# A change to a kernel

A Trainium2 kernel in raw Bass. Each change is traced through the code before it is run; then its result is given, and at the end why.

## The inputs

From the reference program:

~~~python
D_MODEL = 1024
BATCH = 1
SEQ = 256
DEPTH = 2
DEC_BATCH = 1
DEC_SEQ = 1024
PAST_LEN = 256
GRID_W = 64
N_HEADS = 8
QK_NOPE = 64
QK_ROPE = 32
QK_DIM = QK_NOPE + QK_ROPE
V_HEAD = 64
Q_LORA = 384
KV_LORA = 256
CONV_CH = 512
CONV_K = 3
FNET_GROUPS = 4
N_EXPERTS = 16
EXPERT_FF = 512
CAPACITY_FACTOR = 2
ROPE_THETA = 10000.0
EPS = 1e-6
Q_BLOCK = 128
IN0_COLS = Q_LORA + KV_LORA + QK_ROPE + 3 * CONV_CH
MIX0_OUT = N_HEADS * V_HEAD + CONV_CH
kernel_name = 'hybrid_mla_shortconv_fnet_ec_diffusion_step'
_drawn_inputs = setup_inputs
def setup_inputs(seed: int = 0) -> dict:
    key = jax.random.key(seed)
    ks = iter(jax.random.split(key, 40))
    f32 = jnp.float32
    def nrm(shape, scale):
        return jax.random.normal(next(ks), shape, f32) * scale
    def gain(n):
        return 1.0 + 0.05 * jax.random.normal(next(ks), (n,), f32)
    inp = {}
    inp['x_prompt'] = nrm((BATCH, SEQ, D_MODEL), 1.0)
    inp['x_sample'] = nrm((DEC_BATCH, DEC_SEQ, D_MODEL), 1.0)
    inp['c'] = nrm((DEC_BATCH, D_MODEL), 1.0)
    inp['cache_c_kv_l0'] = nrm((DEC_BATCH, PAST_LEN, KV_LORA), 1.0)
    inp['cache_k_rope_l0'] = nrm((DEC_BATCH, PAST_LEN, QK_ROPE), 1.0)
    inp['c_ctx'] = nrm((D_MODEL,), 1.0)
    inp['norm1_l0'] = gain(D_MODEL)
    inp['norm2_l0'] = gain(D_MODEL)
    inp['w_mod_l0'] = nrm((D_MODEL, 6 * D_MODEL), D_MODEL ** -0.5)
    inp['b_mod_l0'] = nrm((6 * D_MODEL,), 0.02)
    inp['w_in_l0'] = nrm((D_MODEL, IN0_COLS), D_MODEL ** -0.5)
    inp['q_a_norm_l0'] = gain(Q_LORA)
    inp['w_q_up_l0'] = nrm((Q_LORA, N_HEADS * QK_DIM), Q_LORA ** -0.5)
    inp['q_norm_l0'] = gain(QK_DIM)
    inp['kv_a_norm_l0'] = gain(KV_LORA)
    inp['w_kv_up_l0'] = nrm((KV_LORA, N_HEADS * (QK_NOPE + V_HEAD)), KV_LORA ** -0.5)
    inp['k_norm_l0'] = gain(QK_DIM)
    inp['conv_w_l0'] = nrm((CONV_K, CONV_CH), CONV_K ** -0.5)
    inp['w_o_l0'] = nrm((MIX0_OUT, D_MODEL), MIX0_OUT ** -0.5)
    inp['w_router_l0'] = nrm((D_MODEL, N_EXPERTS), D_MODEL ** -0.5)
    inp['w_gate_l0'] = nrm((N_EXPERTS, D_MODEL, EXPERT_FF), D_MODEL ** -0.5)
    inp['w_up_l0'] = nrm((N_EXPERTS, D_MODEL, EXPERT_FF), D_MODEL ** -0.5)
    inp['w_down_l0'] = nrm((N_EXPERTS, EXPERT_FF, D_MODEL), EXPERT_FF ** -0.5)
    inp['norm1_l1'] = gain(D_MODEL)
    inp['norm2_l1'] = gain(D_MODEL)
    inp['w_mod_l1'] = nrm((D_MODEL, 6 * D_MODEL), D_MODEL ** -0.5)
    inp['b_mod_l1'] = nrm((6 * D_MODEL,), 0.02)
    inp['w_f_l1'] = nrm((D_MODEL, D_MODEL), D_MODEL ** -0.5)
    inp['w_router_l1'] = nrm((D_MODEL, N_EXPERTS), D_MODEL ** -0.5)
    inp['w_gate_l1'] = nrm((N_EXPERTS, D_MODEL, EXPERT_FF), D_MODEL ** -0.5)
    inp['w_up_l1'] = nrm((N_EXPERTS, D_MODEL, EXPERT_FF), D_MODEL ** -0.5)
    inp['w_down_l1'] = nrm((N_EXPERTS, EXPERT_FF, D_MODEL), EXPERT_FF ** -0.5)
    return inp
def setup_inputs(seed=0):
    import zlib
    import numpy as np
    out = dict(_drawn_inputs(seed))
    spreads = {}
    factors = {'cache_c_kv_l0': 3.856,
     'cache_k_rope_l0': 6.15,
     'q_a_norm_l0': 5.23,
     'q_norm_l0': 8.0,
     'k_norm_l0': 7.612,
     'b_mod_l1': 2.693,
     'norm1_l1': 2.677,
     'norm2_l1': 3.282}
    for name, (base, spread) in spreads.items():
        noise = np.random.default_rng([zlib.crc32(name.encode()), seed]).standard_normal(out[name].shape)
        drawn = base * np.exp(spread * noise) if base else spread * noise
        out[name] = __import__('jax').numpy.asarray(drawn.astype(out[name].dtype))
    for name, factor in factors.items():
        out[name] = (out[name] * factor).astype(out[name].dtype)
    return out
~~~

## The kernel

This version passes the check below. Parts that the changes do not touch are left out, as marked.

~~~python
from contextlib import ExitStack, contextmanager
import numpy as np
import concourse.bass as bass
from concourse import mybir
F32 = mybir.dt.float32
F32R = mybir.dt.float32r
U32 = mybir.dt.uint32
ALU = mybir.AluOpType
ACT = mybir.ActivationFunctionType
AX = mybir.AxisListType
P = 128
D = 1024
# ... lines 13 to 36 left out
BANK = 512
# ... lines 38 to 66 left out
def wait(eng, sem, value):
    if not isinstance(value, int) or value > 0:
        eng.wait_ge(sem, value)
# ... lines 70 to 189 left out
def projections(nc, t, per, room):
    PAIR = 2 * P
    PAIRS = NT // 2
# ... lines 193 to 195 left out
    with Stage(nc, "proj") as s:
# ... lines 197 to 283 left out
        with nc.Block() as block:
# ... lines 285 to 492 left out
            def _(act):
# ... lines 494 to 505 left out
                def latents_kept(n):
                    for b, lo, hi in ((0, 0 if n < NT else QL // P, 4), (1, 4, 5)):
                        act.wait_ge(tp_full[b], tp_uses["lat", n] + 1)
                        act.activation(lat_t[:, lo:hi, :].rearrange("p j c -> p (j c)"),
                                       tp[b][:, (lo % 4) * P:(lo % 4 + hi - lo) * P], ACT.Copy).then_inc(tp_free[b], 1)
                def keys_values(n):
# ... lines 512 to 514 left out
                    ch.add(act.activation(dst[:, :, NOPE:QK], latents(n)[1].unsqueeze(1).broadcast_to([P, HEADS, ROPE]), ACT.Copy))
                    act.activation(dst[:, :, 0:NOPE], kv[:, :, 0:NOPE], ACT.Copy).then_inc(kv_kept, 1)
                    wait(act, v_stored, 16 * use)
                    act.activation(v_out[:].rearrange("p (h c) -> p h c", h=HEADS), kv[:, :, NOPE:NOPE + VH], ACT.Copy).then_inc(kv_kept, 1)
# ... lines 519 to 528 left out
                def queries_kept(n):
                    wait(act, q_stored, 16 * (n - PT))
                    dst = room.q_p[0:QK, n, :] if n < PT else q_out[:]
                    for b in range(2):
                        act.wait_ge(tp_full[b], tp_uses["q", n] + 1)
                        act.activation(dst[:, b * BANK:(b + 1) * BANK], tp[b][0:QK, :], ACT.Copy).then_inc(tp_free[b], 1)
                def u_copy(n):
                    act.wait_ge(u_full, n + 1)
                    wait(act, c_kept, n)
                    act.activation(u_sb[:].rearrange("p j c -> p (j c)"), cv[n % 2][:], ACT.Copy).then_inc(u_kept, 1)
                def b_copy(n):
# ... lines 540 to 542 left out
                    act.activation(gate_b[:, p % 2, half * JH:(half + 1) * JH, :], cv[n % 2][:].rearrange("p (j c) -> p j c", j=JH),
                                   ACT.Copy).then_inc(b_kept, 1)
# ... lines 545 to 727 left out
def attention(nc, t, per, room):
# ... lines 729 to 731 left out
    PAIRS = SLOTS_N // 2
    O_GROUPS = 2 + ST
    with Stage(nc, "attn") as s:
# ... lines 735 to 766 left out
        with nc.Block() as block:
# ... lines 768 to 887 left out
            def _(act):
# ... lines 889 to 899 left out
                def scale(n):
                    b = n % 2
                    act.wait_ge(inv_ready, n + 1)
                    for k, (lo, hi) in enumerate(((0, SEQ), (SEQ, 2 * SEQ)) if context(n) else ((0, BANK), (BANK, K))):
                        a = k if context(n) else 0
                        act.activation(pr[b][:, lo:hi], pr[b][:, lo:hi], ACT.Copy, scale=inv[b][:, a:a + 1]).then_inc(p_scaled, 1)
                def keep(n):
                    if not context(n):
# ... lines 908 to 910 left out
                        act.activation(pr_t[n % 4][:, lo:hi], sc[n % 2][:, lo:hi], ACT.Copy).then_inc(a_kept, 1)
                def out(p):
                    g = group(p)
                    if p == last_pair(g):
# ... lines 915 to 917 left out
                        act.activation(o_sb[g % 2][:], o_ps[:], ACT.Copy).then_inc(o_kept, 1)
# ... lines 919 to 974 left out
class Choice:
# ... lines 976 to 1056 left out
    def keep_bias(self, act):
        act.wait_ge(self.bias_full, 1)
        act.wait_ge(self.prepared, 3)
        act.activation(self.bias[0:NE, :], self.banks[0][0:NE, 0:2], ACT.Copy).then_inc(self.bias_kept, 1)
# ... lines 1061 to 1066 left out
    def keep_near(self, act):
        act.wait_ge(self.turned[0], 2)
        act.activation(self.aff[0:NE, :], self.banks[0][0:NE, 0:DEC // 2], ACT.Copy).then_inc(self.near_kept, 1)
# ... lines 1070 to 1186 left out
def output_and_choice(nc, t, per, room, weights):
    ORDER = list(range(PT, NT)) + list(range(PT))
    with Stage(nc, "mix0") as s:
# ... lines 1190 to 1223 left out
        with nc.Block() as block:
# ... lines 1225 to 1360 left out
            def _(act):
# ... lines 1362 to 1369 left out
                def turned(m):
# ... lines 1371 to 1374 left out
                    act.activation(xh_t[m % 2][:, KD // 2:KD, :].rearrange("p k c -> p (k c)"), tp[1][:], ACT.Copy).then_inc(a_kept, 1)
# ... lines 1376 to 1382 left out
                def scaled(m):
# ... lines 1384 to 1387 left out
                    act.activation(xh[u], y_t[u], ACT.Copy, scale=rt[u][:]).then_inc(xh_ready, 1)
                def turned_both(m):
                    u, count = tiles_routed(m - 2)
                    act.wait_ge(choice.lg_full[u], count)
                    for b, kept in ((0, v_kept), (1, a_kept)):
                        act.wait_ge(tp_full, 2 * m + b + 1)
                        act.activation(xh_t[m % 2][:, 4 * b:4 * b + 4, :].rearrange("p k c -> p (k c)"), tp[b][:], ACT.Copy).then_inc(kept, 1)
                def mixing_weights_kept(lo, hi):
                    for n in range(lo, hi):
# ... lines 1397 to 1399 left out
                        act.activation(stage[n % 4][0:rows, :], acc[0][0:rows, (n % 2) * BANK:(n % 2 + 1) * BANK], ACT.Copy).then_inc(w_kept, 1)
# ... lines 1401 to 1414 left out
                act.activation(stage[N_W % 4][:, 0:GW], acc[0][:, (N_W % 2) * BANK:(N_W % 2) * BANK + GW], ACT.Copy).then_inc(w_kept, 1)
# ... lines 1416 to 1484 left out
class Buffers:
# ... lines 1486 to 1502 left out
    def load_tables(self, sp, t):
# ... lines 1504 to 1508 left out
        for dst, cols in zip(self.edge_n, (slice(0, kp), slice(kp, kp + DEC // 2 + 1))):
# ... lines 1510 to 1806 left out
def fourier_and_choice(nc, t, per, weights):
    PAIRS = 1 + ST // 2
# ... lines 1809 to 1813 left out
    with Stage(nc, "mix1") as s:
# ... lines 1815 to 1829 left out
        scaled_parts = [[part("g0", (2 * u + m) * BANK, BANK) for m in range(2)] for u in range(2)]
# ... lines 1831 to 1847 left out
        eo = [[bank(2 * u + m) for m in range(2)] for u in range(2)]
# ... lines 1849 to 1851 left out
        scale_in, shift_in, gate_in = s.sem("scale_in"), s.sem("shift_in"), s.sem("gate_in")
        w_in = s.sem("w_in")
        ms_ready, roots_ready, edge_ready = s.sem("ms_ready"), s.sem("roots_ready"), s.sem("edge_ready")
        ends_full, ends_kept = s.sem("ends_full"), s.sem("ends_kept")
        ends = s.sb("ends", [P, 2, GROUPS])
        scale_ready, even_ready, odd_ready = s.sem("scale_ready"), s.sem("even_ready"), s.sem("odd_ready")
        full, kept = s.sem("full"), s.sem("kept")
        eo_full, eo_kept, y_ready = s.sem("eo_full"), s.sem("eo_kept"), s.sem("y_ready")
        square_ready, root_ready, xh_ready = s.sem("square_ready"), s.sem("root_ready"), s.sem("xh_ready")
        tp_full, v_kept, a_kept = s.sem("tp_full"), s.sem("v_kept"), s.sem("a_kept")
        y_out, xh_out, y_far, xh_far = s.sem("y_out"), s.sems("xh_out", 2), s.sem("y_far"), s.sems("xh_far", 2)
        a_chain, chain, p_chain = s.sem("a_chain"), s.sem("chain"), s.sem("p_chain")
        mid_copied, mid_ready, parts_copied, half_ready = s.sem("mid_copied"), s.sem("mid_ready"), s.sem("parts_copied"), s.sem("half_ready")
        def near(x, q):
            return x[0][0:P, :] if q == 0 else x[1][(q - 1) * P:q * P, :]
        def columns(x):
            x = x.rearrange("p (g c) -> p g c", g=GROUPS)
            return x[:, :, 1:HG], x[:, :, GW - 1:HG:-1], x[:, :, 0:1], x[:, :, HG:HG + 1]
        def channels(g):
            return slice(g * HG, (g + 1) * HG if g < GROUPS else CM)
        def latent_ends():
            c = [channels(g) for g in range(GROUPS)]
            yield [(p_t[:, g, KP + HS:KP + KS], slice(g, g + 1), [(h_even[1 + j][:, c[g]], cos_s[:, j, HS:KS]) for j in range(ST // 2)]
                    + [(edge[:, 1, c[g]], edge_n[1][:, HS:KS])]) for g in range(GROUPS)]
        def context_products():
            for g in range(GROUPS):
                c = channels(g)
                done = [(p_t[:, g, 0:KP], slice(0, KP), [(h_even[0][:, c], cos_p), (edge[:, 0, c], edge_n[0])]),
                        (q_t[:, g, 0:HP], slice(132, 132 + HP), [(h_odd[0][:, c], sin_p)])]
                if g == GROUPS - 1:
                    c = channels(GROUPS)
                    done.append((p_mid[:, 0:KP], slice(264, 264 + KP), [(h_even[0][:, c], cos_p), (edge[:, 0, c], edge_n[0])]))
                yield done
        MAIN = [(p_t[:, g, KP:KP + HS], slice(0, HS)) for g in range(GROUPS)] + [(q_t[:, g, HP:HP + HS], slice(0, HS)) for g in range(GROUPS)]
        N_MAIN, N_CONTEXT = len(MAIN), GROUPS
        N_FIRST = N_MAIN + 2
        MID_SPANS = [(0, HS // 4 + 1)] + [(q * HS // 4 + 1, (q + 1) * HS // 4 + 1) for q in range(1, 4)]
        N_UNITS = PAIRS + 1
        def halves_before(i):
            return 2 * i + (1 if i < PAIRS - 1 else 2)
        def middle_use(c):
            return 0 if c else halves_before(PAIRS - 1) - 1
        s.clear_ended()
        with nc.Block() as block:
            @block.sync
            def _(sp):
                def x_load(q):
                    sp.dma_start(x_a[:, q, :], near(t["x2"], q)).then_inc(x_in[q], 16)
                def scale_load(c):
                    sp.dma_start(scale[:, c, :], t["mod_rows"][c, D:2 * D].partition_broadcast(P)).then_inc(scale_in, 16)
                x_load(1)
                for c in range(2):
                    sp.dma_start(shift_rows[c], t["mod_rows"][c, 0:D].partition_broadcast(2)).then_inc(shift_in, 16)
                for q in range(2, PAIRS):
                    x_load(q)
                x_load(0)
                scale_load(0)
                for m in range(2):
                    sp.dma_start(w[m], t["w_f_mixed"][m].rearrange("g p e -> p g e")).then_inc(w_in, 16)
                sp.dma_start(w_mid[:], t["w_f_mid"]).then_inc(w_in, 16)
                choice.load(sp)
                sp.wait_ge(even_ready, PAIRS)
                sp.wait_ge(odd_ready, PAIRS)
                for c in (1, 0):
                    sp.dma_start(gate[:, c, :], t["mod_rows"][c, 2 * D:3 * D].partition_broadcast(P)).then_inc(gate_in, 16)
                for i, q in enumerate(ORDER):
                    sp.wait_ge(y_ready, i + 1)
                    if q == 0:
                        sp.wait_ge(half_ready, 2)
                    sp.dma_start(near(t["y"], q), x_a[:, q, :]).then_inc(y_out, 16)
                    sp.wait_ge(xh_ready, 2 * i + 1)
                    sp.dma_start(near(t["xh"], q), xh[i % 2][0]).then_inc(xh_out[i % 2], 16)
                sp.wait_ge(choice.lg_full[1], choice.routed(2, PT))
                weights.load(sp, 0)
                sp.wait_ge(y_out, 16 * PAIRS)
                for u in range(2):
                    sp.wait_ge(xh_out[u], 16 * ((PAIRS + 1 - u) // 2))
            @block.gpsimd
            def _(pool):
                for q in ORDER:
                    pool.indirect_dma_start(x_b[:, q, :], None, t["x2"][min(q, 1)], bass.IndirectOffsetOnAxis(partner[:, q:q + 1], 0)).then_inc(far_in[q], 16)
                ch = Chain(pool, p_chain)
                def context_middle():
                    pool.wait_ge(mid_copied, 4)
                    ch.link(pool.tensor_tensor(mid_rows[:, 0, :], mid_rows[:, 0, :], gate[0:1, 0, :], ALU.mult))
                    pool.tensor_tensor(mid_rows[:, 0, :], mid_rows[:, 0, :], x_b[0:1, 0, :], ALU.add).then_inc(mid_ready, 1)
                def context_half():
                    even, odd = scaled_parts[halves_before(PAIRS - 1) % 2]
                    e = slice(0, BANK)
                    a, b = x_a[:, 0, e], x_b[:, 0, e]
                    pool.wait_ge(parts_copied, 2)
                    ch.add(pool.tensor_tensor(even, even, gate[:, 0, e], ALU.mult))
                    ch.add(pool.tensor_tensor(odd, odd, gate[:, 0, e], ALU.mult))
                    pool.wait_ge(mid_ready, 1)
                    ch.settle()
                    ch.add(pool.tensor_tensor(a, a, even, ALU.add))
                    ch.add(pool.tensor_tensor(b, b, even, ALU.add))
                    ch.settle()
                    pool.tensor_tensor(a, a, odd, ALU.subtract).then_inc(half_ready, 1)
                    ch.link(pool.tensor_tensor(b, b, odd, ALU.add))
                    pool.tensor_copy(x_b[0:1, 0, e], mid_rows[:, 0, e]).then_inc(half_ready, 1)
                for i, q in enumerate(ORDER):
                    at = bass.IndirectOffsetOnAxis(partner[:, q:q + 1], 0)
                    if q == 0:
                        pool.wait_ge(gate_in, 32)
                        context_middle()
                        context_half()
                        pool.wait_ge(half_ready, 2)
                    pool.wait_ge(y_ready, i + 1)
                    pool.indirect_dma_start(t["y"][min(q, 1)], at, x_b[:, q, :], None).then_inc(y_far, 16)
                    pool.wait_ge(xh_ready, 2 * i + 2)
                    pool.indirect_dma_start(t["xh"][min(q, 1)], at, xh[i % 2][1], None).then_inc(xh_far[i % 2], 16)
                pool.wait_ge(y_far, 16 * PAIRS)
                for u in range(2):
                    pool.wait_ge(xh_far[u], 16 * ((PAIRS + 1 - u) // 2))
                    pool.wait_ge(xh_out[u], 16 * ((PAIRS + 1 - u) // 2))
                choice.fetch_first(pool, weights)
            @block.tensor
            def _(pe):
                def product(out, results):
                    for dst, cols, terms in results:
                        for m, (stationary, moving) in enumerate(terms):
                            last = pe.matmul(out[0:dst.shape[0], cols], stationary, moving, start=(m == 0), stop=(m == len(terms) - 1))
                    last.then_inc(full, 1)
                def middle(c, lo, hi):
                    use, k = middle_use(c), KP + HS if c else HP
                    wait(pe, eo_kept, use - 1)
                    for g in range(lo, hi):
                        for quarter in range(4):
                            e = slice(quarter * GW, (quarter + 1) * GW)
                            stationary, moving = (p_t[:, g, k:k + 1], w[0][:, g, e]) if g < GROUPS else (p_mid[:, k:k + 1], w_mid[:, e])
                            last = pe.matmul(eo[use % 2][0][32 * quarter:32 * quarter + 1, 0:GW], stationary, moving, start=(g == 0), stop=(g == GROUPS),
                                             skip_group_check=True)
                    if hi == GROUPS + 1:
                        last.then_inc(eo_full, 1)
                def spots(q):
                    return (slice(KP + (q - 1) * P, KP + q * P), slice(HP + (q - 1) * P, HP + q * P)) if q else (slice(0, HP), slice(0, HP))
# ... lines 1989 to 1995 stand in the diff
                def odd(i, half, lo, hi):
                    use, (_, qs) = halves_before(i) + half, spots(ORDER[i])
                    e = slice(half * BANK, (half + 1) * BANK)
                    for g in range(lo, hi):
                        last = pe.matmul(eo[use % 2][1], q_t[:, g, qs], w[1][:, g, e], start=(g == 0), stop=(g == GROUPS - 1))
                    if hi == GROUPS:
                        last.then_inc(eo_full, 1)
                def turn(i, side):
                    pe.wait_ge(xh_ready, 2 * i + side + 1)
                    for b, sem in ((0, v_kept), (1, a_kept)):
                        wait(pe, sem, 2 * i + side)
                        for j in range(4):
                            k = 4 * b + j
                            last = pe.transpose(tp[b][:, j * P:(j + 1) * P], xh[i % 2][side][:, k * P:(k + 1) * P], per.ident[:])
                        last.then_inc(tp_full, 1)
                def router(i, side):
                    pe.wait_ge(v_kept, 2 * i + side + 1)
                    pe.wait_ge(a_kept, 2 * i + side + 1)
                    b, pos = (side, i) if i < PAIRS - 1 else (2, side)
                    choice.route(pe, b, pos, xh_t[i % 2][side])
                pe.wait_ge(buffers.tables_in, buffers.TABLES)
                for j in range(ST // 2):
                    ends = j == ST // 2 - 1
                    pe.wait_ge(even_ready, j + 1)
                    for g in range(GROUPS):
                        last = pe.matmul(bank(g), h_even[1 + j][:, channels(g)], cos_s[:, j, 0:HS], start=(j == 0), stop=ends)
                        if ends:
                            last.then_inc(full, 1)
                    if j == 0:
                        pe.wait_ge(edge_ready, 2)
                        for g in range(GROUPS):
                            last = pe.matmul(bank(2 * GROUPS - 1)[:, 2 * g:2 * g + 2], edge[:, 1, channels(g)], per.ident[0:2, 0:2], start=True, stop=True,
                                             skip_group_check=True)
                        last.then_inc(ends_full, 1)
                    pe.wait_ge(odd_ready, j + 1)
                    for g in range(GROUPS):
                        if j == 0 and g == GROUPS - 1:
                            pe.wait_ge(ends_kept, 2)
                        last = pe.matmul(bank(GROUPS + g), h_odd[1 + j][:, channels(g)], sin_s[:, j, :], start=(j == 0), stop=ends)
                        if ends:
                            last.then_inc(full, 1)
                for m, results in enumerate(latent_ends()):
                    pe.wait_ge(kept, m + 1)
                    product(bank(m), results)
                pe.wait_ge(kept, 2)
                c = channels(GROUPS)
                for j in range(ST // 2 + 1):
                    for q, (lo, hi) in enumerate(MID_SPANS):
                        stationary, moving = (h_even[1 + j][:, c], cos_s[:, j, lo:hi]) if j < ST // 2 else (edge[:, 1, c], edge_n[1][:, lo:hi])
                        last = pe.matmul(bank(1)[32 * q:32 * q + GROUPS, 0:hi - lo], stationary, moving, start=(j == 0), stop=(j == ST // 2),
                                         skip_group_check=True)
                last.then_inc(full, 1)
                pe.wait_ge(w_in, 48)
                pe.wait_ge(kept, N_FIRST)
                middle(1, 0, GROUPS + 1)
                for i in range(PAIRS - 1):
                    even(i, 0)
                    odd(i, 0, 0, GROUPS)
                    if i == 0:
                        choice.make_bias(pe)
                    even(i, 1)
                    if i:
                        turn(i - 1, 0)
                    odd(i, 1, 0, 2)
                    if i:
                        turn(i - 1, 1)
                    odd(i, 1, 2, GROUPS)
                    if i:
                        router(i - 1, 0)
                        router(i - 1, 1)
                pe.wait_ge(even_ready, PAIRS)
                pe.wait_ge(odd_ready, PAIRS)
                pe.wait_ge(edge_ready, 3)
                pe.wait_ge(eo_kept, middle_use(0))
                for m, results in enumerate(context_products()):
                    product(bank(m), results)
                i = PAIRS - 2
                turn(i, 0)
                turn(i, 1)
                router(i, 0)
# ... lines 2076 to 2093 left out
            def _(act):
                ch = Chain(act, a_chain)
                act.wait_ge(chain, 1)
                def move(n, src, results):
                    act.wait_ge(full, n + 1)
                    for m, (dst, cols, *_) in enumerate(results):
                        done = act.activation(dst, src[0:dst.shape[0], cols], ACT.Copy)
                        if m < len(results) - 1:
                            ch.link(done)
                    done.then_inc(kept, 1)
                def squares(i):
                    q = ORDER[i]
                    act.wait_ge(x_in[q], 16)
                    act.wait_ge(far_in[q], 16)
                    for side, x in enumerate((x_a, x_b)):
                        ch.link(act.activation(squared, x[:, q, :], ACT.Square, accum_out=ms[:, q, side:side + 1]))
                    act.activation(rt[:, q, :], ms[:, q, :], ACT.Sqrt, bias=eps[:], scale=1.0 / D).then_inc(ms_ready, 1)
                ch.link(act.activation(rt_y[:, 0, 0:1], eps[:], ACT.Sqrt))
                squares(0)
                squares(1)
                act.wait_ge(ends_full, 1)
                rows = bank(2 * GROUPS - 1)[:, 0:2 * GROUPS].rearrange("p (g m) -> p m g", m=2)
                for m, power in enumerate((-0.5, 0.5)):
                    act.activation(ends[:, m, :], rows[:, m, :], ACT.Copy, scale=float(DEC) ** power).then_inc(ends_kept, 1)
                act.wait_ge(ends_kept, 2)
                for i in range(2, PAIRS):
                    squares(i)
                def move_even(g):
                    dst, src = p_t[:, g, KP:KP + HS], bank(g)
                    act.wait_ge(full, g + 1)
                    ch.add(act.activation(dst[:, 1:HS:2], src[:, 1:HS:2], ACT.Identity, bias=ends[:, 0, g:g + 1]))
                    ch.add(act.activation(dst[:, 0:1], src[:, 0:1], ACT.Identity, bias=ends[:, 1, g:g + 1]))
                    ch.settle()
                    act.activation(dst[:, 2:HS:2], src[:, 2:HS:2], ACT.Copy).then_inc(kept, 1)
                for g in range(GROUPS):
                    move_even(g)
                for n in range(GROUPS, N_MAIN):
                    move(n, bank(n), [MAIN[n]])
                for m, results in enumerate(latent_ends()):
                    move(N_MAIN + m, bank(m), results)
                act.wait_ge(full, N_FIRST)
                for q, (lo, hi) in enumerate(MID_SPANS):
                    done = act.activation(p_mid[:, KP + lo:KP + hi], bank(1)[32 * q:32 * q + GROUPS, 0:hi - lo], ACT.Copy)
                    if q < 3:
                        ch.link(done)
                done.then_inc(kept, 1)
                def square(i):
                    q = ORDER[i]
                    act.wait_ge(y_ready, i + 1)
                    if q == 0:
                        act.wait_ge(half_ready, 2)
                    for side, x in enumerate((x_a, x_b)):
                        ch.link(act.activation(junk, x[:, q, :], ACT.Square, accum_out=ms_y[:, i, side:side + 1]))
                    act.activation(rt_y[:, i, :], ms_y[:, i, :], ACT.Sqrt, bias=eps[:], scale=1.0 / D).then_inc(square_ready, 1)
                def normalised(i):
                    q, u = ORDER[i], i % 2
                    act.wait_ge(root_ready, i + 1)
                    wait(act, tp_full, 4 * (i - 1))
                    for side, (x, out) in enumerate(((x_a, xh_out), (x_b, xh_far))):
                        wait(act, out[u], 16 * (i // 2))
                        act.activation(xh[u][side], x[:, q, :], ACT.Copy, scale=rt_y[:, i, side:side + 1]).then_inc(xh_ready, 1)
                def turned(i):
                    for side in range(2):
                        act.wait_ge(tp_full, 4 * i + 2 * side + 2)
                        if i >= 2:
                            act.wait_ge(choice.lg_full[side], i - 1)
                        act.activation(xh_t[i % 2][side][:, KD // 2:KD, :].rearrange("p k c -> p (k c)"), tp[1], ACT.Copy).then_inc(a_kept, 1)
                for i in range(PAIRS - 1):
                    square(i)
                    if i == 0:
                        choice.keep_bias(act)
                    normalised(i)
                    if i < PAIRS - 2:
                        turned(i)
                turned(PAIRS - 2)
                choice.keep_batch(act, 0)
                choice.keep_batch(act, 1)
                choice.exponentials(act, 1)
                choice.keep_near(act)
                ch.link(act.activation(rt_y[:, PAIRS - 1, 0:1], eps[:], ACT.Sqrt))
                use = middle_use(0)
                act.wait_ge(eo_full, use + 1)
# ... lines 2176 to 2189 stand in the diff
                for side in range(2):
                    act.wait_ge(choice.lg_full[side], i - 1)
                    for b, sem in ((0, v_kept), (1, a_kept)):
                        act.wait_ge(tp_full, 4 * i + 2 * side + b + 1)
                        act.activation(xh_t[i % 2][side][:, 4 * b:4 * b + 4, :].rearrange("p k c -> p (k c)"), tp[b], ACT.Copy).then_inc(sem, 1)
                choice.keep_batch(act, 2)
                choice.exponentials(act, 0)
            @block.vector
            def _(dve):
                ch = Chain(dve, chain)
                def fold_even(dst, src):
                    first, second, zero, mid = columns(src)
                    main = dst[:, 0:CE].rearrange("p (g c) -> p g c", g=GROUPS)
                    ch.add(dve.tensor_copy(main[:, :, 0:1], zero))
                    ch.add(dve.tensor_copy(dst[:, CE:CM].unsqueeze(2), mid))
                    return dve.tensor_tensor(main[:, :, 1:HG], first, second, ALU.add)
                def invert(i):
                    q = ORDER[i]
                    dve.wait_ge(ms_ready, i + 1)
                    dve.reciprocal(rt[:, q, :], rt[:, q, :]).then_inc(roots_ready, 1)
                    dve.wait_ge(roots_ready, i + 1)
                def make_scale(c):
                    if c:
                        dve.wait_ge(buffers.tables_in, buffers.TABLES)
                    else:
                        dve.wait_ge(scale_in, 16)
                    dve.scalar_tensor_tensor(out=scale[:, c, :], in0=scale[:, c, :], scalar=1.0, in1=norm_g,
                                             op0=ALU.add, op1=ALU.mult).then_inc(scale_ready, 1)
                ch.link(dve.memset(eps[:], EPS))
                ch.add(dve.memset(latent_odd.rearrange("p q (g c) -> p q g c", g=GROUPS)[:, :, :, 0:1], 0.0))
                ch.add(dve.memset(h_odd[0].rearrange("p (g c) -> p g c", g=GROUPS)[:, :, 0:1], 0.0))
                make_scale(1)
                dve.wait_ge(shift_in, 32)
                ch.add(fold_even(edge[:, 0, :], shift_rows[0]))
                fold_even(edge[:, 1, :], shift_rows[1]).then_inc(edge_ready, 1)
                ch.settle()
                dve.wait_ge(edge_ready, 1)
                for i, q in enumerate(ORDER):
                    c = min(q, 1)
                    if i == 0:
                        invert(0)
                    if q == 0:
                        make_scale(0)
                    dve.wait_ge(scale_ready, 1 if q else 2)
                    near_c, far_c = columns(scaled_near), columns(scaled_far)
                    even = h_even[q][:, 0:CE].rearrange("p (g c) -> p g c", g=GROUPS)
                    odd = h_odd[q].rearrange("p (g c) -> p g c", g=GROUPS)
                    ch.add(dve.scalar_tensor_tensor(out=scaled_near, in0=x_a[:, q, :], scalar=rt[:, q, 0:1], in1=scale[:, c, :], op0=ALU.mult, op1=ALU.mult))
                    ch.add(dve.scalar_tensor_tensor(out=scaled_far, in0=x_b[:, q, :], scalar=rt[:, q, 1:2], in1=scale[:, c, :], op0=ALU.mult, op1=ALU.mult))
                    ch.settle()
                    ch.add(dve.tensor_tensor(sides[0], near_c[0], far_c[1], ALU.add))
                    ch.add(dve.tensor_tensor(sides[1], near_c[1], far_c[0], ALU.add))
                    ch.add(dve.tensor_tensor(even[:, :, 0:1], near_c[2], far_c[2], ALU.add))
                    ch.add(dve.tensor_tensor(h_even[q][:, CE:CM].unsqueeze(2), near_c[3], far_c[3], ALU.add))
                    ch.settle()
                    dve.tensor_tensor(even[:, :, 1:HG], sides[0], sides[1], ALU.add).then_inc(even_ready, 1)
                    dve.tensor_tensor(odd[:, :, 1:HG], sides[0], sides[1], ALU.subtract).then_inc(odd_ready, 1)
                    if i + 1 < PAIRS:
                        invert(i + 1)
                    dve.wait_ge(even_ready, i + 1)
                    dve.wait_ge(odd_ready, i + 1)
                    if q < 2:
                        ch.link(dve.tensor_tensor(edge_diff, scaled_near[0:1, :], scaled_far[0:1, :], ALU.subtract))
                        fold_even(edge[0:1, c, :], edge_diff).then_inc(edge_ready, 1)
                        ch.settle()
                        dve.wait_ge(edge_ready, 2 if q else 3)
                choice.prepare_tables(dve)
                dve.wait_ge(kept, N_MAIN)
                choice.prepare_banks(dve)
                dve.wait_ge(gate_in, 32)
                def middle(c):
                    use, q = middle_use(c), c
                    dve.wait_ge(eo_full, use + 1)
                    for quarter in range(4):
                        e, lo = slice(quarter * GW, (quarter + 1) * GW), 32 * quarter
                        last = dve.tensor_tensor(mid_rows[:, c, e], eo[use % 2][0][lo:lo + 1, 0:GW], gate[lo:lo + 1, c, e], ALU.mult)
                        if quarter < 3:
                            ch.add(last)
                    last.then_inc(eo_kept, 1)
                    dve.wait_ge(eo_kept, use + 1)
                    ch.settle()
                    ch.link(dve.tensor_tensor(mid_rows[:, c, :], mid_rows[:, c, :], x_b[0:1, q, :], ALU.add))
                def output(i, half):
                    q, use = ORDER[i], halves_before(i) + half
                    c, e = min(q, 1), slice(half * BANK, (half + 1) * BANK)
                    even, odd = scaled_parts[use % 2]
                    a, b = x_a[:, q, e], x_b[:, q, e]
                    dve.wait_ge(eo_full, use + 1)
# ... lines 2278 to 2284 stand in the diff
                    ch.add(dve.tensor_tensor(b, b, even, ALU.add))
                    ch.settle()
                    last = dve.tensor_tensor(a, a, odd, ALU.subtract)
                    ch.add(last)
                    last = dve.tensor_tensor(b, b, odd, ALU.add)
                    if q < 2:
                        ch.link(last)
                        if q == 0:
                            dve.wait_ge(mid_ready, 1)
                        last = dve.tensor_copy(x_b[0:1, q, e], mid_rows[:, c, e])
                    if half == 0:
                        ch.link(last)
                    else:
                        last.then_inc(y_ready, 1)
                        ch.settle()
                def root(i):
                    dve.wait_ge(square_ready, i + 1)
                    dve.reciprocal(rt_y[:, i, :], rt_y[:, i, :]).then_inc(root_ready, 1)
                def turned(i):
                    for side in range(2):
                        dve.wait_ge(tp_full, 4 * i + 2 * side + 1)
                        if i >= 2:
                            dve.wait_ge(choice.lg_full[side], i - 1)
                        dve.tensor_copy(xh_t[i % 2][side][:, 0:KD // 2, :].rearrange("p k c -> p (k c)"), tp[0]).then_inc(v_kept, 1)
                middle(1)
                for i in range(PAIRS - 1):
                    output(i, 0)
                    if i:
                        turned(i - 1)
                    output(i, 1)
                    if i < PAIRS - 2:
                        root(i)
                last = PAIRS - 2
                context = list(context_products())
                def move(lo, hi):
                    for m in range(lo, hi):
                        dve.wait_ge(full, N_FIRST + m + 1)
                        for n, (dst, cols, _) in enumerate(context[m]):
                            done = dve.tensor_copy(dst, bank(m)[0:dst.shape[0], cols])
                            if n < len(context[m]) - 1:
                                ch.add(done)
                        ch.settle()
                        done.then_inc(kept, 1)
                move(0, 2)
                root(last)
                move(2, N_CONTEXT)
                turned(last)
                choice.add_parts(dve, 0)
                choice.add_parts(dve, 1)
                choice.shift(dve, ch, 1)
                choice.divide(dve, ch, 1)
                choice.keep_affinities(dve, ch, 1)
                choice.rounds(dve, ch, 0, 8)
                output(last + 1, 1)
                choice.rounds(dve, ch, 8, 9)
                root(last + 1)
                choice.rounds(dve, ch, 9, 13)
                choice.add_parts(dve, 2)
                choice.shift(dve, ch, 0)
                choice.rounds(dve, ch, 13, 14)
                choice.divide(dve, ch, 0)
                choice.keep_affinities(dve, ch, 0)
                choice.rounds(dve, ch, 14, 18)
                choice.write_lists(dve, ch)
                choice.write_tables(dve, ch)
def _trunk(nc, t):
    with Stage(nc, "all", True) as s:
        per = Lasting(s)
        ident_in = s.sem("ident_in")
        s.clear_ended()
        with nc.Block() as block:
            @block.sync
            def _(sp):
                sp.dma_start(per.ident[:], t["ident"]).then_inc(ident_in, 16)
                sp.dma_start(per.partner[:], t["partner"]).then_inc(ident_in, 16)
                sp.wait_ge(ident_in, 32)
        layer_0 = dict(t, mod_rows=t["mod_rows_l0"], x1=(t["x_prompt_1"], t["x_sample_1"]))
        layer_1 = dict(t, mod_rows=t["mod_rows_l1"], x2=layer_0["x1"], x1=t["y"])
        with Stage(nc, "shared") as shared:
            with Stage(nc, "layer0") as u:
# ... lines 2365 to 2445 left out
~~~

## The check

Each version is built for the chip and then run in the instruction-level simulator with its race detector on. The run must end, and the outputs must be finite and agree with the reference within bounds. A version can fail by a data race, a semaphore race, a deadlock, NaN or inf, wrong values, a read of memory that it has not written, or a refusal by the build. The simulator fills memory that was never written with NaN and refuses most reads of bytes that still belong to an earlier tile. The race detector takes semaphore waits and drains, with what follows from them, as order. Queue order serves between TensorE's matmuls and transposes, except in the row-tile case below; on another engine it does not order a compute instruction's write after an earlier compute instruction's read, whatever the distance. It also counts as data races, when nothing orders them, two engines on one PSUM bank and 32-partition quadrant, reads included; two matmuls from different row tiles of one tiling mode into one bank and quadrant; and two Pool instructions in which different Q7 cores both read or both write the same 16 partitions, the cores being counted from each operand's start partition. A wait on an engine's compute instruction covers its earlier compute instructions. Most reads of SBUF or PSUM bytes last written under another tensor's name are refused, padding included.

## Change 1, to the kernel above

~~~diff
--- before.py
+++ after.py
@@ -1989,7 +1989,10 @@
                 def even(i, half):
                     use, (ks, _) = halves_before(i) + half, spots(ORDER[i])
                     e = slice(half * BANK, (half + 1) * BANK)
-                    wait(pe, eo_kept, use - 1)
+                    if use == middle_use(0) + 2:
+                        pe.wait_ge(mid_copied, 4)
+                    else:
+                        wait(pe, eo_kept, use - 1)
                     for g in range(GROUPS):
                         pe.matmul(eo[use % 2][0], p_t[:, g, ks], w[0][:, g, e], start=(g == 0), stop=False)
                     pe.matmul(eo[use % 2][0], p_mid[:, ks], w_mid[:, e], start=False, stop=True)
@@ -2176,14 +2179,10 @@
                 for quarter in range(4):
                     act.activation(mid_rows[:, 0, quarter * GW:(quarter + 1) * GW], eo[use % 2][0][32 * quarter:32 * quarter + 1, 0:GW],
                                    ACT.Copy).then_inc(mid_copied, 1)
-                act.wait_ge(mid_copied, 4)
-                act.sem_inc(eo_kept, 1)
                 use = halves_before(PAIRS - 1)
                 act.wait_ge(eo_full, use + 1)
-                for part_kept, bank_full in zip(scaled_parts[use % 2], eo[use % 2]):
-                    act.activation(part_kept, bank_full, ACT.Copy).then_inc(parts_copied, 1)
-                act.wait_ge(parts_copied, 2)
-                act.sem_inc(eo_kept, 1)
+                act.activation(scaled_parts[use % 2][0], eo[use % 2][0], ACT.Copy).then_inc(parts_copied, 1)
+                act.activation(scaled_parts[use % 2][1], eo[use % 2][1], ACT.Copy).then_inc(parts_copied, 1)
                 square(PAIRS - 1)
                 normalised(PAIRS - 1)
                 i = PAIRS - 1
@@ -2278,7 +2277,7 @@
                     ch.add(dve.tensor_tensor(even, eo[use % 2][0], gate[:, c, e], ALU.mult))
                     dve.tensor_tensor(odd, eo[use % 2][1], gate[:, c, e], ALU.mult).then_inc(eo_kept, 1)
                     ch.settle()
-                    dve.wait_ge(eo_kept, use + 1)
+                    dve.wait_ge(eo_kept, use + 1 if q else use - 1)
                     if q == 0:
                         dve.wait_ge(mid_ready, 1)
                     ch.add(dve.tensor_tensor(a, a, even, ALU.add))
~~~

### Trace

1. The diff, in order.
 - PE, `even(i, half)`: for `use == middle_use(0) + 2` the wait on `eo_kept` becomes `pe.wait_ge(mid_copied, 4)`. It guards PSUM `eo[use % 2]`.
 - ACT: after the four `mid_rows` copies, `act.wait_ge(mid_copied, 4)` and `act.sem_inc(eo_kept, 1)` go.
 - ACT: the `zip` loop over `scaled_parts[use % 2]` and `eo[use % 2]` is unrolled; the wait on `parts_copied` and the second `sem_inc(eo_kept, 1)` go.
 - DVE, `output`: the wait becomes `use + 1 if q else use - 1`.

2. The numbers. `DEC_SEQ` is 1024, so `ST` is taken as 8 tiles of 128 and `PAIRS = 1 + ST // 2` as 5. `ORDER`'s definition is left out. The loads, and `gate` loaded for `(1, 0)`, fit q = 0 coming last, as does the use of `halves_before(PAIRS - 1)` for the context.
 - `halves_before(i)` gives 1, 3, 5, 7 for i = 0..3, and 10 for i = 4.
 - `middle_use(1)` is 0 and `middle_use(0)` is 9.
 - So use 0 is the latent middle, 1..8 are the latent halves, 9 is the context middle, 10 and 11 are the context halves.

3. Who raises `eo_kept` now? DVE `middle(1)` raises it once, to 1. `output(i, half)` for i = 0..3 raises it eight times, to 9. `output(last + 1, 1)` is use 11 and raises it to 10. ACT no longer raises it. Before the change ACT made 9 into 10 (use 9) and 11 (use 10), and DVE made 12. All increments are now on one engine.

4. Can any printed wait on `eo_kept` starve? On PE, `wait(pe, eo_kept, use - 1)`:
 - use 1 waits for 0, which `wait` skips; use 5 waits for 4; use 8 waits for 7.
 - `pe.wait_ge(eo_kept, middle_use(0))` before the context products asks 9, reached after use 8.
 - `middle(0, ...)` asks 8.
 - use 10 asks 9, already reached.
 - use 11 equals 9 + 2 and asks `mid_copied` 4 instead.
 On DVE, q nonzero asks use + 1: for use 8 that is 9, its own increment. For q = 0 the only call is use 11; the expression parses as `(use + 1) if q else (use - 1)`, so it asks 10, which is nine earlier increments and its own at the odd multiply. Every printed wait is met. PE lines 2076 to 2093 are left out, so a wait there on 11 cannot be seen.

5. Does `mid_copied` 4 guard the right bank before use 11 overwrites it? Use 11 writes `eo[1][0]` and `eo[1][1]`, banks 2 and 3. The last tenant of `eo[1][0]` is use 9: `middle` writes `eo[use % 2][0]` in rows 0, 32, 64, 96. ACT reads precisely these rows in the four activations, each with `.then_inc(mid_copied, 1)`. The Trainium skill states on its PSUM page that an increment attached to the producing engine instruction fires on completion, so 4 means the four reads are done. Bank 2 is free.

6. What of `eo[1][1]`, bank 3? Use 9 leaves it alone. Use 7's reader is the DVE odd multiply, counted in `eo_kept` 8, and PE has already waited for 9. The context product m = 3 also sat in `bank(3)`, read by DVE `move`, which raises `kept`. The old value 10 of `eo_kept` came from nine DVE increments and ACT's after `mid_copied` 4; PE waited for the nine earlier and now waits for the four directly. PE therefore keeps every order that the old wait gave at this point. No bank conflict appears here.

7. Use 10 in `eo[0]`, banks 0 and 1: ACT waits `eo_full` 11, then copies both banks. `odd` raises `eo_full` after its last matmul, and the `even` matmuls precede it on PE; the Trainium skill says matmuls complete in program order. Does a later write hit these banks while ACT still reads? The printed later uses are only use 11 in banks 2 and 3; `turn` writes `tp` and `router` writes the choice's storage. The old increment for use 10 served, among printed waits, only DVE's count of 12. The location of `tp` and the choice banks is left out, but no printed user of them took its order from that ACT increment.

8. What did DVE lose by asking 10 rather than 12? It no longer learns that ACT finished use 10. In use 11 DVE waits `eo_full` 12, which follows `mid_copied` 4 through PE, so use 9's reads are ordered before its own reads of bank 2. Its bank reads are banks 2 and 3 while ACT may still read 0 and 1: different banks. It writes `scaled_parts[1]`, while ACT writes `scaled_parts[0]`: `part("g0", (2 * u + m) * BANK, BANK)` gives columns 1024 to 2047 against 0 to 1023. Disjoint.

9. The DVE adds then touch `x_a[:, 0, 512:1024]` and `x_b[:, 0, 512:1024]`; Pool's `context_half` takes columns 0 to 511. Row 0 of `x_b` in DVE's half is read by Pool in `context_middle`, and DVE's `mid_ready` 1 wait still stands before its adds. `mid_rows[:, 0, e]` was finished by Pool before `mid_ready`. That order is independent of `eo_kept`.

10. Are the DVE's even and odd results visible to its adds? `even` goes into `ch` and `ch.settle()` is kept. `odd` carries the `eo_kept` increment, and value 10 cannot be reached without it, since the preceding nine are all that else exists. The count 10 is thus exactly a completion wait on the odd multiply.

11. ACT without its own waits: the four `mid_rows` writes go to disjoint column ranges, and Pool waits `mid_copied` 4 before touching them. The two `scaled_parts` writes are disjoint, and Pool waits `parts_copied` 2. Their old contents were read by DVE in use 8; ACT's `square(3)` waited `y_ready` 4, raised by the last add of that output. ACT next runs `square(4)`, which waits `y_ready` 5 and `half_ready` 2; the latter follows Pool's `parts_copied` 2. So even if `junk` shared bytes, the copies would be complete. Operands, shapes and engines are those of the loop, written out.

12. Weighing. The riskiest new access is PE's use 11 overwrite of bank 2, closed by `pe.wait_ge(mid_copied, 4)` on the ACT reads themselves. The shifted DVE threshold counts correctly: 9 + 1 = 10. The remaining doubt is the unprinted PE tail. The forecast is that the version passes.

Verdict before the run: it passes the check (chance of passing: 90 in 100).

### Result

The version passed the check. It also gave the right result on a Trainium2 chip.

## Why change 1 passed

A near version failed with a semaphore race:

~~~text
SemaphoreRace: DVE (I-12149) increments semaphore 196:mix1_eo_kept from 11 to 12 and is not ordered after Pool (I-11062)'s wait for it >= 11, which can be met by Activation (I-11786) (incremented it to 11) and also by this update: on hardware the wait may pass after either.
~~~

From that version to this one (the hunks that bear on the fault; 2 others are left out):

~~~diff
--- before.py
+++ after.py
@@ -1941,6 +1940,5 @@
                     e = slice(0, BANK)
                     a, b = x_a[:, 0, e], x_b[:, 0, e]
-                    pool.wait_ge(parts_copied, 1)
-                    pool.wait_ge(eo_kept, halves_before(PAIRS - 1) + 1)
+                    pool.wait_ge(parts_copied, 2)
                     ch.add(pool.tensor_tensor(even, even, gate[:, 0, e], ALU.mult))
                     ch.add(pool.tensor_tensor(odd, odd, gate[:, 0, e], ALU.mult))
@@ -2178,9 +2179,9 @@
                 for quarter in range(4):
                     act.activation(mid_rows[:, 0, quarter * GW:(quarter + 1) * GW], eo[use % 2][0][32 * quarter:32 * quarter + 1, 0:GW],
-                                   ACT.Copy).then_inc(mid_copied if quarter < 3 else eo_kept, 1)
+                                   ACT.Copy).then_inc(mid_copied, 1)
                 use = halves_before(PAIRS - 1)
                 act.wait_ge(eo_full, use + 1)
                 act.activation(scaled_parts[use % 2][0], eo[use % 2][0], ACT.Copy).then_inc(parts_copied, 1)
-                act.activation(scaled_parts[use % 2][1], eo[use % 2][1], ACT.Copy).then_inc(eo_kept, 1)
+                act.activation(scaled_parts[use % 2][1], eo[use % 2][1], ACT.Copy).then_inc(parts_copied, 1)
                 square(PAIRS - 1)
                 normalised(PAIRS - 1)
@@ -2277,5 +2278,5 @@
                     dve.tensor_tensor(odd, eo[use % 2][1], gate[:, c, e], ALU.mult).then_inc(eo_kept, 1)
                     ch.settle()
-                    dve.wait_ge(eo_kept, use + 1)
+                    dve.wait_ge(eo_kept, use + 1 if q else use - 1)
                     if q == 0:
                         dve.wait_ge(mid_ready, 1)
~~~

The easiest break was the count on `eo_kept`, formerly raised by two engines. Now only DVE raises it: once in `middle(1)`, eight times for the latent halves, and once for use 11, giving 10. `dve.wait_ge(eo_kept, use + 1 if q else use - 1)` asks 10 there, and 10 needs the odd multiply's own increment.

The near version shows what this prevents. Its ACT copy for use 10 ended in `.then_inc(eo_kept, 1)`, and Pool waited with `pool.wait_ge(eo_kept, halves_before(PAIRS - 1) + 1)`, that is 11. DVE's use 11 multiply also increments `eo_kept`, after waiting only for `eo_full` 12 from PE. Nothing printed puts it behind Pool's wait or behind ACT's increment to 11. The message names the three: DVE from 11 to 12, Pool's wait for 11, and Activation's increment to 11. Had DVE come first, Pool could have passed before ACT's odd copy ended (not run). The rule is that an increment which a wait does not count, but which could also meet it, must be ordered after the wait or after the increments that the wait counts.

In the passing version both ACT copies raise `parts_copied`, Pool waits for 2 there, and DVE never touches it. Bank 2 stays safe through `pe.wait_ge(mid_copied, 4)`: those increments sit on ACT's four reads, and the PSUM page of the Trainium skill says engine-attached updates fire on completion.

The trace in hindsight. The forecast was right. Steps 3, 4 and 10 decided it: DVE alone raises `eo_kept`, to 10, and the last wait asks 10. Steps 5 and 8 closed the bank reuse. Step 2 guessed `PAIRS` as 5 and `ORDER` ending in 0; the near message's 11 and 12 fit `halves_before(PAIRS - 1)` = 10. Step 4 could not see the PE tail, and step 7 rested on the unprinted places of `tp` and the choice banks; the pass settles for the simulator that no wait there starves and no conflict arises. The trace did not ask in so many words whether an increment could meet another engine's wait too early: DVE's use 11 increment follows `eo_full` 12, which PE signals only after its own waits on `eo_kept`.

To carry over. When a change takes one engine's increments off a shared semaphore, recount every threshold on it, and check that each remaining increment is ordered after every lower wait by another engine that it could also meet, or after the increments which that wait counts.
